# A change to a kernel

A Trainium2 kernel in raw Bass. Each change is traced through the code before it is run; then its result is given, and at the end why.

## The inputs

From the reference program:

~~~python
D_MODEL = 1024
BATCH = 1
SEQ = 512
DEPTH = 1
DEC_BATCH = 8
DEC_SEQ = 1
PAST_LEN = 4096
PAGE_SIZE = 128
H_A = 4
DK_A = 128
DV_A = 128
CONV_W = 4
H_B = 4
DK_B = 128
DV_B = 256
ROPE_BASE = 10000.0
CHUNK = 64
N_KEYS = 128
N_EXPERTS = N_KEYS * N_KEYS
PEER_HEADS = 8
PEER_DQ = 256
PEER_TOPK = 16
PEER_BLOCK = 128
EPS = 1e-6
QA = H_A * DK_A
VA = H_A * DV_A
QB = H_B * DK_B
VB = H_B * DV_B
CONV_CH = 2 * QA + VA
IN_SIZES = (CONV_CH, VA, H_A, H_A, QB, QB, VB, VB, D_MODEL, D_MODEL)
IN_DIM = CONV_CH + VA + 2 * H_A + 2 * QB + 2 * VB + 2 * D_MODEL
kernel_name = "hybrid_deltanet_retention_peer_step"
_drawn_inputs = setup_inputs
def setup_inputs(seed: int = 0) -> dict:
    key = jax.random.key(seed)
    ks = jax.random.split(key, 24)
    def nrm(k, shape, scale):
        return jax.random.normal(k, shape, jnp.float32) * scale
    dt = jnp.exp(jax.random.uniform(ks[9], (DEPTH, H_A), jnp.float32, math.log(1e-3), math.log(1e-1)))
    return {
        "x_prompt": nrm(ks[0], (BATCH, SEQ, D_MODEL), 1.0),
        "x_sample": nrm(ks[1], (DEC_BATCH, DEC_SEQ, D_MODEL), 1.0),
        "state_conv_a": nrm(ks[2], (DEPTH, DEC_BATCH, CONV_W - 1, CONV_CH), 1.0),
        "state_delta": nrm(ks[3], (DEPTH, DEC_BATCH, H_A, DK_A, DV_A), DK_A ** -0.5),
        "state_ret": nrm(ks[4], (DEPTH, DEC_BATCH, H_B, DK_B, DV_B), 0.5),
        "norm_mix": 1.0 + nrm(ks[5], (DEPTH, D_MODEL), 0.02),
        "w_in": nrm(ks[6], (DEPTH, D_MODEL, IN_DIM), D_MODEL ** -0.5),
        "conv_w": nrm(ks[7], (DEPTH, CONV_W, CONV_CH), CONV_W ** -0.5),
        "a_log": jnp.log(jax.random.uniform(ks[8], (DEPTH, H_A), jnp.float32, 1.0, 16.0)),
        "dt_bias": dt + jnp.log(-jnp.expm1(-dt)),
        "gn_a": 1.0 + nrm(ks[10], (DEPTH, DV_A), 0.02),
        "gn_b": 1.0 + nrm(ks[11], (DEPTH, DV_B), 0.02),
        "w_br_a": nrm(ks[12], (DEPTH, VA, D_MODEL), VA ** -0.5),
        "w_br_b": nrm(ks[13], (DEPTH, VB, D_MODEL), VB ** -0.5),
        "w_out": nrm(ks[14], (DEPTH, D_MODEL, D_MODEL), D_MODEL ** -0.5),
        "norm_ffn": 1.0 + nrm(ks[15], (DEPTH, D_MODEL), 0.02),
        "peer_wq": nrm(ks[16], (DEPTH, D_MODEL, PEER_HEADS * PEER_DQ), D_MODEL ** -0.5),
        "peer_keys": nrm(ks[17], (DEPTH, PEER_HEADS, 2, N_KEYS, PEER_DQ // 2), (PEER_DQ // 2) ** -0.5),
        "peer_u": nrm(ks[18], (DEPTH, N_EXPERTS, D_MODEL), D_MODEL ** -0.5),
        "peer_v": nrm(ks[19], (DEPTH, N_EXPERTS, D_MODEL), PEER_HEADS ** -0.5),
        "norm_final": 1.0 + nrm(ks[20], (D_MODEL,), 0.02),
    }
def setup_inputs(seed=0):
    import zlib
    import numpy as np
    out = dict(_drawn_inputs(seed))
    spreads = {}
    factors = {'gn_a': 30.494, 'gn_b': 33.738, 'norm_final': 25.67, 'norm_ffn': 13.162}
    for name, (base, spread) in spreads.items():
        noise = np.random.default_rng([zlib.crc32(name.encode()), seed]).standard_normal(out[name].shape)
        drawn = base * np.exp(spread * noise) if base else spread * noise
        out[name] = __import__('jax').numpy.asarray(drawn.astype(out[name].dtype))
    for name, factor in factors.items():
        out[name] = (out[name] * factor).astype(out[name].dtype)
    return out
~~~

## The kernel

This version passes the check below. Parts that the changes do not touch are left out, as marked.

~~~python
import numpy as np
from contextlib import ExitStack
import concourse.bass as bass
from concourse import mybir
F32 = mybir.dt.float32
F32R = mybir.dt.float32r
U32 = mybir.dt.uint32
ALU = mybir.AluOpType
ACT = mybir.ActivationFunctionType
AX = mybir.AxisListType
ds = bass.ds
P = 128
D = 1024
DC = D // P
NP_TOK = 512
NS = 8
T = NP_TOK + NS
HALF = T // 2
NT = 5
ROWS = [P, P, P, P, NS]
# ... lines 21 to 39 left out
NK = 128
PH = 8
TOPK = 16
GROUP = 32
STACK = 2 * GROUP + NS
HP = 2 * PH
WCOLS = 256
LEVELS = 7
HK = PH * TOPK
NE = NK * NK
PER_ROW = HK * NS // P
RING = 7
DEEP = 3
AHEAD = 5
BT = NP_TOK - P
WROW = D + BT
# ... lines 56 to 61 stand in the diff
COPIES = 64
COPY = NE // COPIES
COPY_FROM = {"proj_a": 0, "cv": 12, "dp": 18, "proj_b": 42, "branches": 53, "w_out": 57}
COPY_CHUNKS = {"proj_a": (2, 8), "proj_b": (4, 8), "branches": (4, 8)}
COPY_BEHIND = {"proj_a": 6, "proj_b": 7, "w_out": 7}
SIDE = 2 * H + 2 * DC
# ... lines 68 to 108 left out
def fence(eng, ins, sem, value):
    ins.then_inc(sem, 1)
    eng.wait_ge(sem, value)
class Own:
    def __init__(self, eng, sem):
        self.eng, self.sem, self.n = eng, sem, 0
    def fence(self, ins):
        self.n += 1
        fence(self.eng, ins, self.sem, self.n)
def begin(sp, loads, sem):
    for dst, src in loads:
        sp.dma_start(dst, src).then_inc(sem, 16)
def wait(eng, sem, value):
    if isinstance(value, int) and value <= 0:
        return
    eng.wait_ge(sem, value)
class Core:
    def __init__(self, nc, ctx):
        self.nc, self.ctx = nc, ctx
    def sb(self, name, shape, dt=F32, ctx=None, side=None):
        return (ctx or self.ctx).enter_context(self.nc.sbuf_tensor(name, shape, dt, side=side))
    def sem(self, name):
        self.sems.append(self.nc.alloc_semaphore(name=name))
        return self.sems[-1]
    def copy_values(self, sp, n):
        part = ds(n * COPY, COPY)
        sp.dma_start(self.value_rows[part, P:P + D], self.peer_uv[part, D:2 * D]).then_inc(self.values_copied, 16)
# ... lines 136 to 147 left out
def flat(t):
    return t[:, :, :].rearrange("p a b -> p (a b)")
@phase
def load_constants(k, a):
# ... lines 152 to 174 left out
    with nc.Block() as block:
        @block.sync
        def _(sp):
            sp.dma_start(k.square[:, :], a["c_square"]).then_inc(loaded, 16)
            sp.dma_start(vec_rows[0:DC, :], a["norm_mix"][0].rearrange("(c p) -> c p", p=P)).then_inc(loaded, 16)
            sp.dma_start(vec_rows[DC:2 * DC, :], a["norm_ffn"][0].rearrange("(c p) -> c p", p=P)).then_inc(loaded, 16)
            sp.dma_start(vec_rows[2 * DC:n_conv, :], a["conv_w"][0].rearrange("i (c p) -> (i c) p", p=P)).then_inc(loaded, 16)
            sp.dma_start(vec_rows[n_conv:n_conv + 1, :], a["gn_a"]).then_inc(loaded, 16)
            sp.dma_start(vec_rows[n_conv + 1:nvec, :], a["gn_b"][0].rearrange("(c p) -> c p", p=P)).then_inc(loaded, 16)
            sp.dma_start(k.a_neg[:, :], a["a_log"].to_broadcast([P, H])).then_inc(loaded, 16)
            sp.dma_start(k.dtb[:, :], a["dt_bias"].to_broadcast([P, H])).then_inc(loaded, 16)
# ... lines 186 to 202 left out
def first_norm(k, src, gain, hi, lo, load, extra):
    nc = k.nc
    with ExitStack() as ctx:
        sb = lambda n, s, dt=F32: k.sb("norm1_" + n, s, dt, ctx)
# ... lines 207 to 209 left out
        gain_loaded, stored, cleared, squared, rooted = (k.sem("norm1_" + n) for n in
            ("gain_loaded", "stored", "cleared", "squared", "rooted"))
        own_s, made, turned, hi_done, lo_done = (k.sem("norm1_" + n) for n in
# ... lines 213 to 215 left out
        with nc.Block() as block:
            @block.sync
            def _(sp):
                for t, r in enumerate(ROWS):
                    sp.dma_start(src[0:r, t, :], load[t]).then_inc(loaded[t], 16)
                    if t == 0:
                        sp.dma_start(gains_row[:, :], gain.to_broadcast([P, D])).then_inc(gain_loaded, 16)
# ... lines 223 to 226 left out
            def _(act):
# ... lines 228 to 233 left out
                def upper(t):
                    act.wait_ge(turned, t + 1)
                    act.activation(hi[:, :, tile(t)], x_ps(t), ACT.Copy).then_inc(hi_done, 1)
                act.wait_ge(cleared, 1)
# ... lines 238 to 243 left out
            def _(dve):
                own = Own(dve, own_s)
                def make(t):
# ... lines 247 to 249 left out
                    wait(dve, turned, t - 1)
                    dve.scalar_tensor_tensor(xn[0:r, t % 2, :], src[0:r, t, :], ms[0:r, t:t + 1], gains_row[0:r, :],
                                             ALU.mult, ALU.mult).then_inc(made, 1)
                def lower(t):
                    dve.wait_ge(hi_done, t + 1)
                    dve.tensor_tensor(lo[:, :, tile(t)], x_ps(t), hi[:, :, tile(t)].bitcast(F32),
                                      ALU.subtract).then_inc(lo_done, 1)
                dve.memset(ms[:, :], 0.0).then_inc(cleared, 1)
                dve.wait_ge(gain_loaded, 16)
# ... lines 259 to 280 left out
def stream(k, name, jobs, extra=(), first_raw=None, then=None, beside=(), follow_needs=(), late=()):
    nc = k.nc
    PARTS = 4
    with ExitStack() as ctx:
# ... lines 285 to 306 left out
        def chunks(eng, job, chunk0, go):
            first = int(chunk0 == 0)
# ... lines 309 to 315 left out
        with nc.Block() as block:
            @block.sync
            def _(sp):
                for job, chunk0, _r, _l in plan():
                    def load(i, b):
                        very_first = chunk0 == 0 and isinstance(i, int) and i == 0
                        if very_first and b == 0:
                            for n in range(PARTS if first_raw is None else 0):
                                sp.dma_start(raw[0][:, part(n), :], job.w[:, part(n), 0:WCOLS]).then_inc(w_first[n], 16)
                            return
                        sp.wait_ge(w_lo_done, chunk0 + 2 * i + b + 1)
                        sp.dma_start(raw[b][:, 0:job.kc, :],
                                     job.w[:, :, ds((2 * i + b) * WCOLS, WCOLS)]).then_inc(w_loaded[b], 16)
                        if very_first:
                            for n, ((dst, src), done) in enumerate(zip(extra, extra_done)):
                                if n not in late:
                                    sp.dma_start(dst, src).then_inc(done, 16)
                        elif copy_chunks[0] <= chunk0 + 2 * (0 if chunk0 else 1) and chunk0 < copy_chunks[1]:
                            k.copy_values(sp, copy_from + chunk0 - copy_chunks[0] + 2 * i + b)
# ... lines 335 to 347 left out
            def _(act):
# ... lines 349 to 352 left out
                gated = [job for job in jobs if job.gate is not None]
                def step(here, i, after):
                    job, chunk0, result0, least = here
                    for b in range(2):
                        for n in range(job.results):
# ... lines 358 to 363 left out
                            if job.gate is not None:
                                act.wait_ge(extra_done[gated.index(job)], 16)
# ... lines 366 to 368 left out
                            ps = k.pv[q % 2]
                            if job.turned:
                                act.activation(job.out(i, q), ps[:, :, 0:HALF], job.func).then_inc(taken, 1)
                            else:
                                act.activation(job.out(i, b, n), ps[0:ROWS[n], 0, 0:WCOLS], job.func).then_inc(taken, 1)
                plans = list(plan())
                for n in range(PARTS):
                    if first_raw is None:
                        act.wait_ge(w_first[n], 16)
                    act.activation(whi[0][:, part(n), :], raw[0][:, part(n), :], ACT.Copy).then_inc(first_hi, 1)
# ... lines 379 to 432 left out
            def _(pe):
                def products_of(job, chunk0, result0, i, b, n):
                    q = b * job.results + n
                    pe.wait_ge(taken, result0 - FREE_W + 2 * job.results * i + q + 1)
                    ps = k.pv[q % 2]
# ... lines 438 to 454 left out
                for job, chunk0, result0, least in plan():
                    first = int(chunk0 == 0)
# ... lines 457 to 467 left out
def mm3(pe, out, kc, left, lhi, llo, right, rhi, rlo, before=None):
    for c in range(kc):
        if before is not None:
            before(c)
        pe.matmul(out, left(llo, c), right(rhi, c), start=(c == 0), stop=False)
        pe.matmul(out, left(lhi, c), right(rlo, c), start=False, stop=False)
        ins = pe.matmul(out, left(lhi, c), right(rhi, c), start=False, stop=(c == kc - 1))
    return ins
class Side:
    def __init__(self, k, name, ctx):
        before = sum(list(SIDE_BESIDE.values())[:list(SIDE_BESIDE).index(name)])
# ... lines 479 to 483 left out
        sb = lambda n, s, dt=F32: [k.sb(f"{name}_{n}{b}", s, dt, ctx) for b in two]
        if not self.halves:
            return
        self.raw, self.w_hi, self.w_lo = sb("w_raw", [P, DC, P]), sb("w_hi", [P, DC, P], F32R), sb("w_lo", [P, DC, P], F32R)
        self.result = sb("result", [P, 1, T])
# ... lines 489 to 491 left out
    def load(self, sp, n):
        if n < len(self.tiles):
            wait(sp, self.split, n - 1)
            sp.dma_start(self.raw[n % 2][:, :, :],
                         columns(self.w, side_column(self.tiles[n]), P)).then_inc(self.loaded[n % 2], 16)
    def on_sync(self, sp, other_loads=None):
# ... lines 498 to 501 left out
        for n, tile in enumerate(self.tiles):
# ... lines 503 to 507 left out
            sp.dma_start(self.dram[:, tile:tile + 1, :], self.result[n % 2][:, :, :]).then_inc(self.stored[n % 2], 16)
        for b in range(2 if self.halves else 0):
            wait(sp, self.stored[b], 16 * ((len(self.tiles) + 1 - b) // 2))
    def on_gpsimd(self, pool):
        for n in range(len(self.tiles)):
            pool.wait_ge(self.rounded, n + 1)
            pool.tensor_tensor(self.w_lo[n % 2][:, :, :], self.raw[n % 2][:, :, :],
                               self.w_hi[n % 2][:, :, :].bitcast(F32), ALU.subtract).then_inc(self.split, 1)
    def quarters(self, pe, count):
        for _ in range(min(count, 2 * self.halves - self.quarter)):
# ... lines 518 to 521 left out
            if part == 0:
                pe.wait_ge(self.split, n + 1)
                wait(pe, self.taken, q - 1)
# ... lines 525 to 531 left out
    def round(self, act, n):
        if n < len(self.tiles):
            act.wait_ge(self.loaded[n % 2], 16 * (n // 2 + 1))
            wait(act, self.products, 2 * n - 2)
            act.activation(self.w_hi[n % 2][:, :, :], self.raw[n % 2][:, :, :], ACT.Copy).then_inc(self.rounded, 1)
    def on_scalar(self, act, first=0, last=None, open_=True):
# ... lines 538 to 542 left out
    def take(self, act, q):
        n, h = divmod(q, 2)
        act.wait_ge(self.products, q + 1)
        if h == 1:
            self.round(act, n + 2)
        wait(act, self.stored[n % 2], 16 * (n // 2))
        act.activation(self.result[n % 2][:, 0, h * HALF:(h + 1) * HALF], self.k.pb[6 + h][:, 0:HALF],
                       ACT.Copy).then_inc(self.taken, 1)
def side_column(tile):
    return COL_QK_B + tile * P if tile < 2 * H else COL_SEL_A + (tile - 2 * H) * P
def first_chunk(w, c0):
# ... lines 554 to 562 stand in the diff
        scores[TOPK * u + 8] = u + 1
        retrieve |= {TOPK * u + j: (u + 1, n) for n, j in enumerate((9, 11, 13, 15))}
        weight[TOPK * u + 17], normalise[TOPK * u + 18] = u + 1, u + 1
    scores |= {112: sample, 122: PH, 133: PH + 1}
    retrieve |= {b: (sample, n) for n, b in enumerate((113, 115, 117, 119))}
    retrieve |= {b: (PH, n) for n, b in enumerate((123, 125, 127, 129))}
    retrieve |= {b: (PH + 1, n) for n, b in enumerate((134, 136, 138, 140))}
    weight |= {121: sample, 131: PH, 142: PH + 1}
    normalise |= {122: sample, 132: PH}
    return retrieve, scores, weight, normalise
def columns(w, c0, n):
    return w.rearrange("(c p) n -> p c n", p=P)[:, :, c0:c0 + n]
# ... lines 575 to 581 left out
def small_projection(k, pre, hi, lo, beta, logd, early):
    nc = k.nc
    n = 2 * H
    with ExitStack() as ctx:
# ... lines 586 to 596 left out
        with nc.Block() as block:
            @block.sync
            def _(sp):
                side.on_sync(sp, lambda: begin(sp, early, early_loaded))
                wait(sp, early_loaded, 16 * len(early))
# ... lines 602 to 655 left out
def convolve(k, a, o, pre, k_tok, v_tok, st):
# ... lines 657 to 659 left out
    with ExitStack() as ctx:
# ... lines 661 to 677 left out
        with nc.Block() as block:
# ... lines 679 to 728 left out
            def _(dve):
# ... lines 730 to 759 left out
                for n in range(2 * H):
                    dve.wait_ge(spread, n + 1)
                    dve.scalar_tensor_tensor(pre[:, n, 0:T], pre[:, n, 0:T], DK ** -0.5 if n < H else 1.0,
                                             flat(k.pv[1 + n % 2])[:, 0:T], ALU.mult, ALU.mult).then_inc(normed, 1)
# ... lines 764 to 793 left out
def delta_solve(k, pre, k_tok, v_tok, beta, logd, masks, kept):
# ... lines 795 to 797 left out
    with ExitStack() as ctx:
        LT, X, XT, QK, kbg, gC = kept
        B = k.sb("B", [P, 2, H, P], F32, ctx)
# ... lines 801 to 810 left out
        b_done, y_mm, y_done, z_mm, x_done, scaled, kd_done = (k.sem("dp_" + n) for n in
# ... lines 812 to 985 left out
class StateUpdate:
# ... lines 987 to 993 left out
    def on_scalar(self, act, b):
        if b < NS:
            wait(act, self.outer, self.units * (b - 1))
            act.activation(self.key_of[0:STACK, b % 2, :], self.keys[0:STACK, :], ACT.Copy,
                           scale=self.k.whose8[0:STACK, b:b + 1]).then_inc(self.masked, 1)
# ... lines 999 to 1026 left out
        self.cleared, self.upper = k.sem(name + "_cleared"), k.sem(name + "_upper")
# ... lines 1028 to 1037 left out
def delta_finish(k, a, o, pre, k_tok, v_tok, beta, logd, gate, kept, hi, lo, early):
# ... lines 1039 to 1041 left out
    with ExitStack() as ctx:
        sb = lambda n, shape, dt=F32: k.sb("df_" + n, shape, dt, ctx)
# ... lines 1044 to 1051 left out
        sem = lambda n: k.sem("df_" + n)
# ... lines 1053 to 1055 left out
        own_s, e_done, kq_cleared, ready_q, ready_g, small, small_taken, states_mm, q_copied, dv_done, sample_out = (sem(n) for n in
            ("own", "e_done", "kq_cleared", "ready_q", "ready_g", "small", "small_taken", "states_mm", "q_copied", "dv_done",
             "sample_out"))
        early_loaded, cleared, squared, rooted, ready, turned, hi_done, lo_done, stacked = (sem(n) for n in
# ... lines 1060 to 1071 left out
        with nc.Block() as block:
# ... lines 1073 to 1165 left out
            def _(dve):
# ... lines 1167 to 1189 left out
                def scale(t):
# ... lines 1191 to 1198 left out
                def lower(t):
                    r = ROWS[t]
                    dve.wait_ge(hi_done, t + 1)
                    dve.scalar_tensor_tensor(lo[:, :, t * P:t * P + r], bank(turn_bank(t))[:, :, 0:r], k.gn_a,
                                             hi[:, :, t * P:t * P + r].bitcast(F32), ALU.mult, ALU.subtract).then_inc(lo_done, 1)
# ... lines 1204 to 1243 left out
            def _(act):
# ... lines 1245 to 1259 left out
                def upper(t):
                    r = ROWS[t]
                    act.wait_ge(turned, t + 1)
                    act.activation(hi[:, :, t * P:t * P + r], bank(turn_bank(t))[:, :, 0:r], ACT.Copy,
                                   scale=k.gn_a).then_inc(hi_done, 1)
# ... lines 1265 to 1303 left out
def retention(k, a, o, qk_b, v_b, kb_tok, S_sample, key_rows, value_rows, gate, hi, lo, early):
# ... lines 1305 to 1307 left out
    with ExitStack() as ctx:
# ... lines 1309 to 1322 left out
        qk_mm, a_done, own_s, os_mm, s_done, o_done, stored = (k.sem("rp_" + n) for n in
# ... lines 1324 to 1326 left out
        early_loaded, squared, rooted, ready, turned, hi_done, lo_done, cleared = (k.sem("gate_b_" + n) for n in
# ... lines 1328 to 1335 left out
        with nc.Block() as block:
# ... lines 1337 to 1349 left out
            def _(pe):
                def scores(t):
                    wait(pe, a_done, t)
# ... lines 1353 to 1356 left out
                def turn(j):
                    t, r = ORDER[j], ROWS[ORDER[j]]
                    pe.wait_ge(ready, j + 1)
                    for c in range(2):
                        wait(pe, lo_done, 2 * (j - 1) + c + 1)
# ... lines 1362 to 1410 left out
            def _(dve):
# ... lines 1412 to 1420 left out
                def scale(j):
# ... lines 1422 to 1429 left out
                def lower(j):
                    t, r = ORDER[j], ROWS[ORDER[j]]
                    for c in range(2):
                        dve.wait_ge(hi_done, 2 * j + c + 1)
                        dve.scalar_tensor_tensor(lo[:, c:DC:2, t * P:t * P + r], turn_ps(c, r), k.gn_b[:, c:c + 1],
                                                 hi[:, c:DC:2, t * P:t * P + r].bitcast(F32),
                                                 ALU.mult, ALU.subtract).then_inc(lo_done, 1)
# ... lines 1437 to 1441 left out
                dve.memset(ss[:, :, :], 0.0).then_inc(cleared, 1)
# ... lines 1443 to 1483 left out
            def _(act):
# ... lines 1485 to 1491 left out
                def upper(j):
                    t, r = ORDER[j], ROWS[ORDER[j]]
                    for c in range(2):
                        act.wait_ge(turned, 2 * j + c + 1)
                        act.activation(hi[:, c:DC:2, t * P:t * P + r], turn_ps(c, r), ACT.Copy,
                                       scale=k.gn_b[:, c:c + 1]).then_inc(hi_done, 1)
# ... lines 1498 to 1503 left out
                act.wait_ge(cleared, 1)
# ... lines 1505 to 1536 left out
def experts(k, a, o, x_hi, x_lo, x_first, h_store, again, q, keys, keysT, h_tok, gains_row, h_out, uv_row):
    nc = k.nc
    TILES = NT - 1
    UNITS = TILES * PH
    SAMPLE = UNITS
    SLOTS = TILES * HK + PER_ROW
    PAIRS = HK + PER_ROW
    LAST = TILES - 1
    order = [*range(HK), *range(HK * TILES, SLOTS), *range(HK, HK * TILES)]
    tiles = [0, TILES, *range(1, TILES)]
    ends = [p + 1 for p, n in enumerate(order) if p + 1 == SLOTS or order[p + 1] // HK != n // HK]
# ... lines 1548 to 1557 stand in the diff
    with ExitStack() as ctx:
        sb = lambda n, s, dt=F32: k.sb("ex_" + n, s, dt, ctx)
        w_raw = [sb(f"w_raw{b}", [P, DC, P]) for b in range(DEEP)]
        w_hi, w_lo = ([sb(f"{n}{b}", [P, DC, P], F32R) for b in range(DEEP)] for n in ("w_hi", "w_lo"))
        z_rows = sb("z_rows", [P, DEEP, BT])
        q_s = sb("q_s", [P, HP, PH * NS])
        spread = q_s[:, :, :].rearrange("p a b -> p (a b)")[:, 0:SPREADS * P].rearrange("p (n c) -> p n c", c=P)
        rest = sb("rest", [P, 2, NK])
        top, top_f, top_i = sb("top", [P, 2, TOPK]), sb("top_f", [P, 2, TOPK]), sb("top_i", [P, 2, TOPK], U32)
        cand, hot = sb("cand", [P, TOPK, TOPK]), sb("hot", [P, 2, TOPK, TOPK])
        sel, pick = sb("sel", [P, TOPK], U32), sb("pick", [P, 2, TOPK], U32)
        res = sb("res", [P, 2, TOPK])
        best = sb("best", [P, UNITS + 1, TOPK])
        gate = k.ret[:, SLOTS:SLOTS + (UNITS + 1) * TOPK].rearrange("p (u k) -> p u k", k=TOPK)
# ... lines 1572 to 1578 stand in the diff
        x_of = lambda t: x_first if t == 0 else x_rest[:, t - 1, :]
        v_rows = flat(uv_row)
        sem = lambda n: k.sem("ex_" + n)
# ... lines 1582 to 1589 stand in the diff
        h_loaded, stored = several("h_loaded", 2), several("stored", 2)
        summed, squared, rooted, ready = (sem(n) for n in ("summed", "squared", "rooted", "ready"))
        gain_loaded, x_out, x_in, sample_out, sample_in = (sem(n) for n in
            ("gain_loaded", "x_out", "x_in", "sample_out", "sample_in"))
        h_stored, norm_cleared, norm_squared, norm_rooted, x_made = (sem(n) for n in
            ("h_stored", "norm_cleared", "norm_squared", "norm_rooted", "x_made"))
        keys_turned, keys_done, x_turned, hi_done, lo_done = (sem(n) for n in
            ("keys_turned", "keys_done", "x_turned", "hi_done", "lo_done"))
# ... lines 1598 to 1604 stand in the diff
        def gate_of(n):
            return gate[:, n // TOPK, n % TOPK:n % TOPK + 1] if n < TILES * HK else gate_s[:, n % HK:n % HK + 1]
        def by_dve(i):
            return i not in (2, 3, 4)
        def lowered(eng, i):
            if by_dve(i):
                eng.wait_ge(split_v, sum(by_dve(m) for m in range(i + 1)))
# ... lines 1612 to 1622 stand in the diff
            eng.tensor_tensor(w_lo[b][:, :, :], w_raw[b][:, :, :], w_hi[b][:, :, :].bitcast(F32),
                              ALU.subtract).then_inc(split_v if by_dve(i) else split_p, 1)
        def row_used(eng, p):
            if p in by_vector:
                eng.wait_ge(vector_done, on_vector[p + 1])
            else:
                eng.wait_ge(v_done, on_tensor[p + 1])
        def value_at(b):
            first = PAIRS % RING * 2 * D
# ... lines 1632 to 1640 left out
        with nc.Block() as block:
            @block.sync
            def _(sp):
                def fetch(j):
                    t, r = tiles[j], ROWS[tiles[j]]
                    wait(sp, stored[j % 2], 16 * (j // 2))
                    sp.dma_start(fin[0:r, j % 2, :], h_store[t * P:t * P + r, :]).then_inc(h_loaded[j % 2], 16)
                def result(j):
                    t = tiles[j]
                    out = o["y_p"][0, t * P:(t + 1) * P, :] if t < TILES else o["y_s"][:, 0, :]
                    sp.wait_ge(ready, j + 1)
                    sp.dma_start(out, fin[0:ROWS[t], j % 2, :]).then_inc(stored[j % 2], 16)
# ... lines 1653 to 1662 stand in the diff
                    to = k.value_rows[b * P:(b + 1) * P, :]
                    sp.dma_start(to[:, 0:P], z_rows[:, b % DEEP, 0:P]).then_inc(z_stored[b % DEEP], 16)
                    sp.dma_start(to[:, P + D:WROW], z_rows[:, b % DEEP, P:BT]).then_inc(z_stored[b % DEEP], 16)
                load(0)
                load(1)
                for dst, src in h_out:
                    sp.dma_start(dst, src).then_inc(h_stored, 16)
                load(2)
                sp.wait_ge(h_stored, 32)
# ... lines 1672 to 1679 stand in the diff
                        sp.wait_ge(x_made, NT)
                        sp.dma_start(again["x"], x_of(TILES)[0:NS, :]).then_inc(x_out, 16)
                        sp.wait_ge(x_out, 16)
                    if i == 124:
                        sp.wait_ge(gated, place[SAMPLE] + 1)
                        sp.wait_ge(idx_ready, place[SAMPLE] + 1)
                        for name, x in (("eidx", eidx), ("gate", gate)):
                            per_head = again[name].rearrange("(b h j) c -> h b (j c)", b=NS, h=PH)
                            for h in range(PH):
                                sp.dma_start(per_head[h], x[h * NS:(h + 1) * NS, SAMPLE, :]).then_inc(sample_out, 16)
                    if i == 126:
                        sp.wait_ge(sample_out, 16 * 2 * PH)
                        sp.dma_start(eidx_s[:, :], again["eidx"]).then_inc(sample_in, 16)
                        sp.dma_start(gate_s[:, :], again["gate"]).then_inc(sample_in, 16)
                    if i == 12:
                        each = P // NS
# ... lines 1696 to 1706 stand in the diff
            @block.gpsimd
            def _(pool):
                def gather_pair(p):
                    n = order[p]
                    u = n // TOPK
                    if n % TOPK == 0 and u < SAMPLE:
                        pool.wait_ge(idx_ready, place[u] + 1)
                    if n % TOPK == 0 and u == SAMPLE:
                        pool.wait_ge(sample_in, 32)
                    if p == 0:
                        pool.wait_ge(keys_turned, HP // 4)
# ... lines 1718 to 1725 left out
                def gather_value(p):
                    n = order[p]
                    u = n // TOPK
                    if n % TOPK == 0:
                        pool.wait_ge(idx_ready, place[u] + 1)
# ... lines 1731 to 1738 left out
                    pool.indirect_dma_start(value_slot(p)[0], None, k.value_rows,
                                            bass.IndirectOffsetOnAxis(ap=eidx[:, u, n % TOPK:n % TOPK + 1], axis=0),
                                            element_offset=0 if n // HK == 1 else P).then_inc(value_loaded[b], 16)
# ... lines 1742 to 1745 left out
                for p in range(AHEAD, PAIRS):
                    gather_pair(p)
                pool.wait_ge(k.values_copied, 16 * COPIES)
                for b in range(DEEP):
                    pool.wait_ge(z_stored[b], 32 * len(range(b, NE // P, DEEP)))
                for p in range(PAIRS, SLOTS):
# ... lines 1752 to 1768 stand in the diff
                    wait(pe, s_free, j - 1)
                    for p in range(2):
                        out = score_bank(j)[0:r, p * NK:(p + 1) * NK]
                        if u == 0:
# ... lines 1773 to 1783 stand in the diff
                    ins.then_inc(s_mm, 1)
                def add_row(p):
                    t = order[p] // HK
                    r, j = ROWS[t], tiles.index(t)
                    begins = ends[j - 1]
                    first = all(m in by_vector for m in range(begins, p))
                    last = all(m in by_vector for m in range(p + 1, ends[j]))
                    if first and j >= 2:
# ... lines 1792 to 1811 left out
                def turn_tile(t):
                    r = ROWS[t]
                    pe.wait_ge(x_made, t + 1)
                    wait(pe, lo_done, t - 1)
# ... lines 1816 to 1826 left out
                for n in range(2):
                    lowered(pe, n)
                    ins = mm3(pe, k.pb[4][:, n * P:(n + 1) * P], DC, lambda x, c: x[:, c, :], w_hi[n], w_lo[n],
                              lambda x, c: x[:, c, 0:P], x_hi, x_lo)
                ins.then_inc(first_q, 1)
                turn_tile(2)
                pe.wait_ge(keys_done, HP // 4)
                scores(0)
                turn_tile(3)
# ... lines 1836 to 1854 stand in the diff
                        scores(u + 3)
            @block.scalar
            def _(act):
                def upper(i):
                    b = i % DEEP
                    act.wait_ge(w_loaded[b], 16 * (i // DEEP + 1))
# ... lines 1861 to 1873 stand in the diff
                    act.activation(z_rows[:, b % DEEP, :], k.pb[b % 2][:, 0:BT], ACT.Gelu).then_inc(z_made, 1)
                def weight(u):
                    r = rows(u)
                    act.wait_ge(idx_ready, place[u] + 1)
                    act.activation(gate[0:r, u, :], best[0:r, u, :], ACT.Exp, bias=shift[0:r, u:u + 1],
                                   accum_out=tot[0:r, u:u + 1]).then_inc(expd, 1)
                def row(p):
                    n = order[p]
                    c = coef[:, n:n + 1]
                    act.wait_ge(dotted, p + 1)
                    fence(act, act.activation(c, c, ACT.Gelu), weighed, 2 * p + 1)
                    if n < HK:
                        act.wait_ge(gated, place[n // TOPK] + 1)
                    else:
                        act.wait_ge(sample_in, 32)
                    fence(act, act.activation(c, c, ACT.Copy, scale=gate_of(n)), weighed, 2 * p + 2)
                    if n >= HK:
                        wait(act, v_done, on_tensor[p] - SPREADS + 1)
                        act.activation(spread[:, on_tensor[p] % SPREADS, 0:NS], k.whose, ACT.Copy,
                                       scale=c).then_inc(spread_done, 1)
# ... lines 1894 to 1900 stand in the diff
                    r = ROWS[t]
                    fence(act, act.activation(squares[0:r, :], h_tok[0:r, t, :], ACT.Square, scale=D ** -0.5,
                                              accum_out=norm_ms[0:r, t:t + 1]), norm_squared, t + 1)
                    act.activation(norm_ms[0:r, t:t + 1], norm_ms[0:r, t:t + 1], ACT.Sqrt,
                                   bias=k.eps[0:r, :]).then_inc(norm_rooted, 1)
                def keys_out(g):
                    act.wait_ge(keys_turned, g + 1)
                    act.activation(keysT[:, 4 * g:4 * g + 4, :].rearrange("p a b -> p (a b)"), k.pb[4 + g],
                                   ACT.Copy).then_inc(keys_done, 1)
                def upper_x(t):
                    act.wait_ge(x_turned, t + 1)
                    act.activation(x_hi[:, :, tile(t)], x_ps(t), ACT.Copy).then_inc(hi_done, 1)
# ... lines 1913 to 1927 left out
                act.activation(q[:, 0:2, 0:P], k.pb[4][:, 0:2 * P].rearrange("p (n t) -> p n t", n=2),
                               ACT.Copy).then_inc(first_taken, 1)
                upper_x(2)
                upper(2)
                upper_x(3)
                upper_x(4)
                act.wait_ge(cleared, 1)
                for i, (kind, n) in enumerate(blocks):
# ... lines 1936 to 1956 stand in the diff
                        root(add_at[p - 1])
                act.activation(unused[:, :], k.eps[:, :], ACT.Sqrt)
                root(NT - 1)
            @block.vector
            def _(dve):
                own = Own(dve, own_s)
                two = range(2)
                eights = (slice(0, 8), slice(8, 16))
                def scored(u):
                    return score_bank(place[u])[0:rows(u), :].rearrange("p (n c) -> p n c", n=2)
                def axes_first(u):
                    r, ps = rows(u), scored(u)
                    dve.wait_ge(s_mm, place[u] + 1)
# ... lines 1970 to 2013 left out
                def dot(p):
# ... lines 2015 to 2020 left out
                    dve.tensor_tensor_reduce(u, u, x, 1.0, 0.0, ALU.mult, ALU.add, coef[:, n:n + 1]).then_inc(dotted, 1)
                def add_vector(p):
# ... lines 2023 to 2025 left out
                    wait(dve, vector_done, on_vector[p])
# ... lines 2027 to 2033 left out
                def picked(p):
                    n, m = order[p], p - PAIRS
                    z = value_slot(p)[2]
                    dve.wait_ge(gated, place[n // TOPK] + 1)
# ... lines 2038 to 2040 left out
                    else:
                        wait(dve, v_done, on_tensor[p] - SPREADS + 1)
                        dve.scalar_tensor_tensor(spread[:, on_tensor[p] % SPREADS, :], z, gate_of(n), k.eye,
                                                 ALU.mult, ALU.mult).then_inc(diagonal, 1)
                def normalise(u):
                    r = rows(u)
                    dve.wait_ge(expd, place[u] + 1)
                    own.fence(dve.reciprocal(tot[0:r, u:u + 1], tot[0:r, u:u + 1]))
                    dve.tensor_scalar(gate[0:r, u, :], gate[0:r, u, :], tot[0:r, u:u + 1], None, ALU.mult).then_inc(gated, 1)
                def add(j):
                    r = ROWS[tiles[j]]
                    last = ends[j] - (VECTOR_LAST if j == NT - 1 else 0)
                    wait(dve, vector_done, on_vector[last])
# ... lines 2054 to 2060 left out
                    if j == NT - 1:
# ... lines 2062 to 2064 left out
                        dve.wait_ge(vector_done, on_vector[SLOTS])
# ... lines 2066 to 2068 left out
                def scale(j):
                    t, r = tiles[j], ROWS[tiles[j]]
                    dve.wait_ge(gain_loaded, 16)
# ... lines 2072 to 2088 left out
                dve.memset(q_s[:, :, :], 0.0).then_inc(cleared, 1)
                make_x(0)
                make_x(1)
                lower(dve, 0)
                lower_x(0)
                lower(dve, 1)
                make_x(2)
                lower_x(1)
                make_x(3)
                make_x(4)
                lower_x(2)
# ... lines 2100 to 2110 stand in the diff
                    if p == HK:
                        add(0)
                    if i in retrieve_at:
# ... lines 2114 to 2125 stand in the diff
                    if i in PARTS_AT and u + 2 < UNITS:
                        retrieve(u + 2, PARTS_AT.index(i))
                    if i == 15 and u + 2 < UNITS:
# ... lines 2129 to 2131 left out
                    if p - 4 in add_at:
                        scale(add_at[p - 4])
                add(NT - 1)
                scale(NT - 1)
def program(nc, a, o, h_store, side_dram, again, value_rows):
    w_in = a["w_in"][0]
    with ExitStack() as whole:
        k = Core(nc, whole)
        k.pv = [whole.enter_context(nc.psum_tensor(f"ps{n}", [P, 2, 512], F32)) for n in range(4)]
        k.pb = [k.pv[n // 2][:, n % 2, :] for n in range(8)]
        norm2 = ExitStack()
        load_constants(k, a)
        x_hi, x_lo = k.sb("x_hi", [P, DC, T], F32R), k.sb("x_lo", [P, DC, T], F32R)
# ... lines 2145 to 2147 left out
        with ExitStack() as c:
            x_tok = k.sb("x_tok", [P, NT, D], F32, c)
            first_norm(k, x_tok, a["norm_mix"], x_hi, x_lo,
                          load=[a["x_prompt"][0, t * P:(t + 1) * P, :] for t in range(4)] + [a["x_sample"][:, 0, :]],
# ... lines 2152 to 2219 left out
        x_first = k.sb("x_first", [P, D])
# ... lines 2221 to 2254 left out
~~~

## The check

Each version is built for the chip and then run in the instruction-level simulator with its race detector on. The run must end, and the outputs must be finite and agree with the reference within bounds. A version can fail by a data race, a semaphore race, a deadlock, NaN or inf, wrong values, a read of memory that it has not written, or a refusal by the build. The simulator fills memory that was never written with NaN and refuses most reads of bytes that still belong to an earlier tile.

## Change 1, to the kernel above

~~~diff
--- before.py
+++ after.py
@@ -56,6 +56,8 @@
 VALUE_SLOT = D + 2 * P
 VALUES = 10
 ROWS_FROM = 8
+FULL = 3
+QUERY_ROWS = [8 + 9 * n for n in range(2 * (PH - FULL) - 2)]
 SPREADS = 6
 PARTS_AT = (1, 4, 7, 10)
 VECTOR_LAST = 1
@@ -554,9 +556,10 @@
     return columns(w, c0, WCOLS)
 def expert_blocks():
     out, z = [("q", 0), ("q", 1)], iter(range(NE // P))
-    for u in range(PH - 1):
-        out += [("q", 2 * (u + 1) + j // 3) if j in (0, 3) else ("z", next(z)) for j in range(TOPK)]
-    return out + [("z", n) for n in z]
+    for u in range(1, PH):
+        kind = "q" if u < FULL else "first"
+        out += [(kind, 2 * u + j // 3) if j in (0, 3) else ("z", next(z)) for j in range(TOPK)]
+    return out + [("z", n) for n in z], [("rest", n) for n in range(2 * FULL, HP)]
 def unit_schedule(sample):
     retrieve, scores, weight, normalise = {}, {}, {1: 0}, {2: 0}
     for u in range(PH - 1):
@@ -1548,10 +1551,14 @@
     add_at = {ends[j] + 3: j for j in range(1, NT - 1)}
     turns = [*range(PH), SAMPLE, *range(PH, UNITS)]
     place = {x: j for j, x in enumerate(turns)}
-    blocks = expert_blocks()
+    blocks, later = expert_blocks()
+    B = len(blocks)
+    all_blocks = blocks + later
+    query_at = {PAIRS + m: B + 2 + n for n, m in enumerate(QUERY_ROWS)}
     rests = {HK + PER_ROW + 4 * m + 3 for m in range((SLOTS - PAIRS) // 4)}
     late = {PAIRS + m for m in range(12)} | {ends[3] + m for m in range(12)}
-    by_vector = {*range(HK), *(rests - late), *range(SLOTS - VECTOR_LAST, SLOTS)}
+    more = {PAIRS + m for m in range(12, QUERY_ROWS[-1] + 9) if m % TOPK in (5, 13)}
+    by_vector = {*range(HK), *(rests - late), *more, *range(SLOTS - VECTOR_LAST, SLOTS)}
     rows_upto = lambda p, kind: sum((m in by_vector) == kind for m in range(p))
     on_tensor, on_vector = ([rows_upto(p, kind) for p in range(SLOTS + 1)] for kind in (False, True))
     retrieve_at, scores_at, weight_at, normalise_at = unit_schedule(SAMPLE)
@@ -1572,7 +1579,7 @@
         shift, tot = sb("shift", [P, UNITS + 1]), sb("tot", [P, UNITS + 1])
         eidx = sb("eidx", [P, UNITS + 1, TOPK], U32)
         eidx_s, gate_s = sb("eidx_s", [P, PER_ROW], U32), sb("gate_s", [P, PER_ROW])
-        x_rep, gain = sb("x_rep", [P, D])[:, :], w_raw[1][:, :, :].rearrange("p c n -> p (c n)")
+        x_rep, gain = [sb("x_rep", [P, D])[:, :]] * 2
         coef = k.ret[:, 0:SLOTS]
         fin, ms, unused = sb("fin", [P, 2, D]), sb("ms", [P, NT]), sb("unused", [P, 1])
         x_rest = flat(q)[:, 4 * D:8 * D].rearrange("p (t d) -> p t d", d=D)
@@ -1582,8 +1589,8 @@
         several = lambda n, count: [k.sem(f"ex_{n}{b}") for b in range(count)]
         w_loaded, z_stored = several("w_loaded", DEEP), several("z_stored", DEEP)
         rounded, split_v, split_p, z_mm, z_made = (sem(n) for n in ("rounded", "split_v", "split_p", "z_mm", "z_made"))
-        q_mm, q_done, s_mm, s_free, own_s, idx_ready, expd, cleared, gated = (sem(n) for n in
-            ("q_mm", "q_done", "s_mm", "s_free", "own", "idx_ready", "expd", "cleared", "gated"))
+        q_mm, q_done, rest_mm, rest_done, s_mm, s_free, own_s, idx_ready, expd, cleared, gated = (sem(n) for n in
+            ("q_mm", "q_done", "rest_mm", "rest_done", "s_mm", "s_free", "own", "idx_ready", "expd", "cleared", "gated"))
         pair_loaded, value_loaded = several("pair_loaded", RING), several("value_loaded", VALUES)
         dotted, weighed, spread_done, diagonal, v_done, vector_done = (sem(n) for n in
             ("dotted", "weighed", "spread_done", "diagonal", "v_done", "vector_done"))
@@ -1598,7 +1605,8 @@
         first_q, first_taken = sem("first_q"), sem("first_taken")
         k.sems.append(k.values_copied)
         norm_ms, squares = sb("norm_ms", [P, NT]), uv_row[:, 3, 0:D]
-        tile = lambda t: slice(t * P, t * P + ROWS[t])
+        at_column = lambda t: t * P + (NS if 0 < t < TILES else 0) if t < TILES else P
+        tile = lambda t: slice(at_column(t), at_column(t) + ROWS[t])
         x_ps = lambda t: k.pv[t % 2].rearrange("p b (c t) -> p (b c) t", t=P)[:, :, 0:ROWS[t]]
         def rows(u):
             return P if u < SAMPLE else PH * NS
@@ -1612,11 +1620,13 @@
             else:
                 eng.wait_ge(split_p, sum(not by_dve(m) for m in range(i + 1)))
         def multiplied(eng, i):
-            kind, n = blocks[i]
+            kind, n = all_blocks[i]
             if kind == "z":
                 eng.wait_ge(z_mm, n + 1)
+            elif kind == "first":
+                eng.wait_ge(q_mm, n + 1)
             else:
-                eng.wait_ge(q_mm, 2 * n + 2)
+                eng.wait_ge(rest_mm, n + 1)
         def lower(eng, i):
             eng.wait_ge(rounded, i + 1)
             b = i % DEEP
@@ -1653,10 +1663,10 @@
                     if j + 2 < NT:
                         fetch(j + 2)
                 def load(i):
-                    kind, n = blocks[i]
+                    kind, n = all_blocks[i]
                     if i >= DEEP:
                         lowered(sp, i - DEEP)
-                    src = columns(a["peer_wq"][0], n * P, P) if kind == "q" else a["peer_ut"][n]
+                    src = a["peer_ut"][n] if kind == "z" else columns(a["peer_wq"][0], n * P, P)
                     sp.dma_start(w_raw[i % DEEP][:, :, :], src).then_inc(w_loaded[i % DEEP], 16)
                 def store(b):
                     sp.wait_ge(z_made, b + 1)
@@ -1672,8 +1682,7 @@
                 fetch(0)
                 fetch(1)
                 for i, (kind, n) in enumerate(blocks):
-                    if i + DEEP < len(blocks):
-                        load(i + DEEP)
+                    load(i + DEEP)
                     if i and blocks[i - 1][0] == "z":
                         store(blocks[i - 1][1])
                     if i == 8:
@@ -1696,11 +1705,14 @@
                         for b in range(NS):
                             sp.dma_start(x_rep[b * each:(b + 1) * each, :],
                                          again["x"][b:b + 1, :].to_broadcast([each, D])).then_inc(x_in, 16)
-                    if i == len(blocks) - 1:
-                        lowered(sp, len(blocks) - 2)
-                        sp.dma_start(gain, a["norm_final"].unsqueeze(0).to_broadcast([P, D])).then_inc(gain_loaded, 16)
                 store(blocks[-1][1])
-                for j in range(NT):
+                sp.wait_ge(dotted, PAIRS)
+                sp.dma_start(gain, a["norm_final"].unsqueeze(0).to_broadcast([P, D])).then_inc(gain_loaded, 16)
+                result(0)
+                result(1)
+                for i in range(B + DEEP, len(all_blocks)):
+                    load(i)
+                for j in range(2, NT):
                     result(j)
                 sp.wait_ge(stored[0], 16 * 3)
                 sp.wait_ge(stored[1], 16 * 2)
@@ -1752,17 +1764,21 @@
                     gather_value(p)
             @block.tensor
             def _(pe):
-                def queries(i, n):
+                def queries(i, kind, n):
                     lowered(pe, i)
-                    for h in range(2):
-                        wait(pe, q_done, 2 * n + h - 1)
-                        mm3(pe, k.pb[4 + h][:, 0:HALF], DC, lambda x, c: x[:, c, :], w_hi[i % DEEP], w_lo[i % DEEP],
-                            lambda x, c: x[:, c, h * HALF:(h + 1) * HALF], x_hi, x_lo).then_inc(q_mm, 1)
+                    if kind != "rest":
+                        wait(pe, q_done, n)
+                        mm3(pe, k.pb[4][:, 0:P + NS], DC, lambda x, c: x[:, c, :], w_hi[i % DEEP], w_lo[i % DEEP],
+                            lambda x, c: x[:, c, 0:P + NS], x_hi, x_lo).then_inc(q_mm, 1)
+                    if kind != "first":
+                        wait(pe, rest_done, n)
+                        mm3(pe, k.pb[5][:, 0:BT], DC, lambda x, c: x[:, c, :], w_hi[i % DEEP], w_lo[i % DEEP],
+                            lambda x, c: x[:, c, P + NS:T], x_hi, x_lo).then_inc(rest_mm, 1)
                 def activities(i, b):
                     lowered(pe, i)
                     wait(pe, z_made, b - 1)
                     mm3(pe, k.pb[b % 2][:, 0:BT], DC, lambda x, c: x[:, c, :], w_hi[i % DEEP], w_lo[i % DEEP],
-                        lambda x, c: x[:, c, P:NP_TOK], x_hi, x_lo).then_inc(z_mm, 1)
+                        lambda x, c: x[:, c, P + NS:T], x_hi, x_lo).then_inc(z_mm, 1)
                 def scores(u):
                     j, r = place[u], rows(u)
                     t, h = divmod(u, PH)
@@ -1773,11 +1789,11 @@
                             pe.wait_ge(first_taken, 1)
                         if u < SAMPLE:
                             if u:
-                                pe.wait_ge(q_done, 4 * h + 4)
+                                pe.wait_ge(q_done if t == 0 else rest_done, 2 * h + 2)
                             ins = pe.matmul(out, q[:, 2 * h + p, t * P:(t + 1) * P], keysT[:, 2 * h + p, :],
                                             start=True, stop=True)
                         else:
-                            pe.wait_ge(q_done, 2 * HP)
+                            pe.wait_ge(q_done, HP)
                             for h in range(PH):
                                 ins = pe.matmul(out, q_s[:, 2 * h + p, :], keysT[:, 2 * h + p, :],
                                                 start=(h == 0), stop=(h == PH - 1))
@@ -1836,19 +1852,23 @@
                 turn_tile(4)
                 pe.wait_ge(lo_done, NT)
                 for i, (kind, n) in enumerate(blocks):
-                    if kind == "q":
-                        queries(i, n)
+                    if kind == "z":
+                        activities(i, n)
                     else:
-                        activities(i, n)
+                        queries(i, kind, n)
                     if i in scores_at:
                         scores(scores_at[i])
                     if HK <= i - ROWS_FROM - 1 < PAIRS:
                         add_row(i - ROWS_FROM - 1)
-                for p in range(len(blocks) - ROWS_FROM - 1, PAIRS):
+                for p in range(B - ROWS_FROM - 1, PAIRS):
                     add_row(p)
                 scores(PH + 2)
+                for n, (kind, block) in enumerate(later[0:2]):
+                    queries(B + n, kind, block)
                 for p in range(PAIRS, SLOTS):
                     u, i = divmod(order[p], TOPK)
+                    if p in query_at:
+                        queries(query_at[p], *all_blocks[query_at[p]])
                     if p not in by_vector:
                         add_row(p)
                     if i == TOPK - 2 and u + 3 < UNITS:
@@ -1861,13 +1881,14 @@
                     if i >= DEEP:
                         multiplied(act, i - DEEP)
                     act.activation(w_hi[b][:, :, :], w_raw[b][:, :, :], ACT.Copy).then_inc(rounded, 1)
-                def take(n, h):
-                    act.wait_ge(q_mm, 2 * n + h + 1)
-                    ps = k.pb[4 + h]
-                    if h:
-                        act.activation(q_s[:, n, n // 2 * NS:(n // 2 + 1) * NS], ps[:, HALF - NS:HALF], ACT.Copy)
-                    end = min((h + 1) * HALF, NP_TOK)
-                    act.activation(q[:, n, h * HALF:end], ps[:, 0:end - h * HALF], ACT.Copy).then_inc(q_done, 1)
+                def take(kind, n):
+                    if kind != "rest":
+                        act.wait_ge(q_mm, n + 1)
+                        act.activation(q_s[:, n, n // 2 * NS:(n // 2 + 1) * NS], k.pb[4][:, P:P + NS], ACT.Copy)
+                        act.activation(q[:, n, 0:P], k.pb[4][:, 0:P], ACT.Copy).then_inc(q_done, 1)
+                    if kind != "first":
+                        act.wait_ge(rest_mm, n + 1)
+                        act.activation(q[:, n, P:NP_TOK], k.pb[5][:, 0:BT], ACT.Copy).then_inc(rest_done, 1)
                 def activate(b):
                     act.wait_ge(z_mm, b + 1)
                     wait(act, z_stored[b % DEEP], 32 * (b // DEEP))
@@ -1894,7 +1915,7 @@
                 def root(j):
                     t, r = tiles[j], ROWS[tiles[j]]
                     act.wait_ge(summed, j + 1)
-                    fence(act, act.activation(flat(k.pv[2])[0:r, :], fin[0:r, j % 2, :], ACT.Square, scale=D ** -0.5,
+                    fence(act, act.activation(x_first[0:r, :], fin[0:r, j % 2, :], ACT.Square, scale=D ** -0.5,
                                               accum_out=ms[0:r, t:t + 1]), squared, j + 1)
                     act.activation(ms[0:r, t:t + 1], ms[0:r, t:t + 1], ACT.Sqrt, bias=k.eps[0:r, :]).then_inc(rooted, 1)
                 def square(t):
@@ -1936,21 +1957,26 @@
                     if i and blocks[i - 1][0] == "z":
                         activate(blocks[i - 1][1])
                     elif i:
-                        take(blocks[i - 1][1], 0)
-                        take(blocks[i - 1][1], 1)
-                    if i and i + 2 < len(blocks):
+                        take(*blocks[i - 1])
+                    if i:
                         upper(i + 2)
                     if 0 <= i - ROWS_FROM < PAIRS:
                         row(i - ROWS_FROM)
                     if i in weight_at:
                         weight(weight_at[i])
                 activate(NE // P - 1)
-                for p in range(len(blocks) - ROWS_FROM, PAIRS):
+                for p in range(B - ROWS_FROM, PAIRS):
                     row(p)
                 root(0)
+                take(*later[0])
                 root(1)
+                take(*later[1])
                 for p in range(PAIRS, SLOTS):
                     u, i = divmod(order[p], TOPK)
+                    if p + 6 in query_at:
+                        upper(query_at[p + 6])
+                    if p - 2 in query_at:
+                        take(*all_blocks[query_at[p - 2]])
                     if i == 13 and u + 2 < UNITS:
                         weight(u + 2)
                     if p - 1 in add_at and add_at[p - 1] > 1:
@@ -2100,11 +2126,11 @@
                 lower_x(3)
                 lower_x(4)
                 retrieve(0)
-                for i in range(len(blocks)):
+                for i in range(B):
                     p = i - ROWS_FROM
                     if 0 <= p < PAIRS:
                         dot(p)
-                    if 5 <= i + 2 < len(blocks) and by_dve(i + 2):
+                    if i + 2 >= 5:
                         lower(dve, i + 2)
                     if 0 < p <= HK:
                         add_vector(p - 1)
@@ -2114,12 +2140,14 @@
                         retrieve(*retrieve_at[i])
                     if i in normalise_at:
                         normalise(normalise_at[i])
-                for p in range(len(blocks) - ROWS_FROM, PAIRS):
+                for p in range(B - ROWS_FROM, PAIRS):
                     dot(p)
                 scale(0)
                 normalise(PH + 1)
                 for p in range(PAIRS, SLOTS):
                     u, i = divmod(order[p], TOPK)
+                    if p + 4 in query_at:
+                        lower(dve, query_at[p + 4])
                     picked(p)
                     if p - 1 in by_vector and p - 1 >= PAIRS:
                         add_vector(p - 1)
~~~

### Trace

1. Hunks in order.
- Constants: `FULL = 3`, `QUERY_ROWS` = 8, 17, ..., 71 (8 values).
- `expert_blocks`: kinds "q", "first", "z", plus a second list of "rest" for n = 6..15.
- Schedule: `B`, `all_blocks`, `query_at`, and `more` added to `by_vector`.
- `gain` moves from `w_raw[1]` to `x_rep`.
- Semaphores `rest_mm`, `rest_done` are added.
- `tile` is remapped in `x_hi`/`x_lo`.
- `multiplied` and `load` cover new kinds.
- SP: loads run to 146, gain loads after `dotted`, then results 0 and 1, loads 147..153, results 2..4.
- PE: `queries` splits over pb[4] (136 columns) and pb[5] (384). `activities` reads 136:520. `scores` has new waits. Later queries are added.
- ACT: `take` is split, `root` squares into `x_first`, and `upper`/`take` run in the late loop.
- DVE: `lower` runs to 145, then 146..153 in the late loop.

2. Counts. HK = 128, PER_ROW = 8, PAIRS = 136, SLOTS = 520. Blocks: 2 + 7*16 + 30 = 144 as before, so B = 144. Positions 0, 1 and u = 1, 2 give "q" n = 0..5; u = 3..7 give "first" n = 6..15. "rest" n = 6..15 are blocks 144..153. `query_at` = {144: 146, 153: 147, 162: 148, ..., 207: 153}. Every n gets one token-0/sample part and one rest part.

3. Does the column map cover x exactly? `at_column` gives tile 0 at 0, samples at 128, tiles 1..3 at 136, 264, 392, ending at 520. The slices 0:136 and 136:520 match it, and `upper_x` uses `tile`. The body of `lower_x` is left out, so its use of `tile` is not seen. Widths 136 and 384 fp32 each fit one 512-word bank.

4. Semaphore values. `q_mm` rises once per n in 0..15, and so does `rest_mm`: "q" blocks supply 1..6, later blocks 7..16. PE `wait(pe, q_done, n)` proves take n-1 has emptied pb[4]; `rest_done` does the same for pb[5]. In `multiplied`, a "q" block waits `rest_mm`, its second and last group; "first" waits `q_mm`. Both name the last reader of that weight slot.
For n = 0 there is no wait. pb[4] earlier held the first-query result, closed by `first_taken` in `scores(0)`, ahead of queries on PE; the keys in pb[4] and pb[5] are closed by `keys_done`.

5. `q_s` is written from `k.pb[4][:, P:P + NS]` on ACT just before the `q_done` activation; ACT is strict FIFO. The sample scores wait `q_done` >= 16, reached only after n = 15. `spread` aliases `q_s`, but "rest" takes never write `q_s`, so the late takes cannot damage it.

6. Weight ring. `load(i + DEEP)` reaches 146 at i = 143. ACT `upper(i + 2)` covers 3..145, with 0..2 before the loop (upper(2) printed, 0 and 1 left out). DVE `lower` covers 5..145. Late uppers occur at p = 138, 147, 156, ..., 201; lowers at 140, 149, ..., 203; queries at 144, ..., 207; takes at 146, ..., 209. Each `load` waits the lowering three blocks back, and that lowering waits `rounded`, so both raw readers are done. `w_lo` of 147 is written after `rounded` >= 148, which follows `multiplied(144)` = `rest_mm` >= 7.

7. Gain over `x_rep`: is a dot still reading? `sp.wait_ge(dotted, PAIRS)` needs all 136 dots, and sample dots are among them. SP first stores block 127, which needs `z_made` 128 from ACT's `activate(NE // P - 1)`, and that does not need gain. DVE `scale(0)` waits `gain_loaded`, after its last dot. No cycle.

8. Can the boundary deadlock? PE: `scores(10)` needs `rest_done` >= 6, present. queries(144) needs `rest_done` >= 6 and lowered 144, done by DVE at i = 142. queries(145) needs `rest_done` >= 7, from ACT `take(*later[0])` after `root(0)`; `summed` 1 comes from add(0) at i = 136. ACT `root(1)` needs add(1) at DVE p = 139. There picked(139) wants `v_done` >= 11-6+1 = 6, and PE has 8 from rows 128..135. `take(*later[1])` then needs queries(145), already enabled. This closes.

9. SP holds load(147) behind `result(1)`, so behind `scale(1)` at DVE p = 143 (139 + 4). DVE reaching 143 needs ACT's upper(146) at p = 138, whose load was issued earlier, and `v_done` >= 10, which PE reaches with rows 136 and 137 after queries(145). ACT asks for weights 147 only at p = 147, and DVE for its rounding at 149. Neither lies before 143 on DVE, so the suspected loop is absent.

10. Scores deadlines. scores(11) at p = 150 needs `rest_done` 8, from later[1]. scores(12) at 166 needs 10: queries at 144 and 153, takes at 146 and 155. scores(13) at 182 needs 12: takes 164, 173. scores(14) at 198 needs 14: takes 182, 191. scores(15) at 214 needs 16: takes 200, 209. ACT at 209 needs weight(14), p = 213, only afterwards, and the PE query at 207 needs DVE at 203. DVE's retrieve(15) starts at p = 217. Units 16 up find the count complete.

11. `root` into `x_first`: who still reads it? Tile-0 dots do, but ACT passed `dotted` >= 136 in row(135) before `root(0)`. PE's transpose of tile 0 ended before `upper_x(0)`. `x_out` reads `x_of(TILES)`, inside q. Successive roots are fenced. Moving it frees pb[4] and pb[5]; earlier roots wrote pv[2] through the whole late phase, so accumulators there would already have been overwritten. `score_bank` itself is left out.

12. q aliases `x_rest` in heads 8..15. "first" n = 8 is taken at about i = 51, as early as the old take, well after the i = 8 `x_out` wait; the rest writes come later still. Columns P:512 and 0:P are disjoint, so late takes do not touch unit 0..7 operands.

13. `more`: offsets 13, 21, ..., 77, rows 149..213, never 3 mod 4 and outside `late` (136..147 and 392..403). PE skips them by `p not in by_vector`; DVE runs `add_vector(p - 1)`; `row_used`, `on_tensor`, `on_vector`, `first`, `last` all derive from the set. The first vector row of tile 1 moves from 151 to 149. Bodies of `add_vector` and part of `picked` are left out, but the printed waits are counted generically. The `fin` slot it may need is refetched after result(0), before load(147).

14. Space: `gain` needs no new bytes and two semaphores are added. ACT writes SBUF and reads PSUM, both legal.

15. No fault was found. The riskiest new access is the late pb[5] write and its weight ring around p = 136..155, closed by `wait(pe, rest_done, n)` and `multiplied`'s `rest_mm`. Second is gain over `x_rep`, closed by `sp.wait_ge(dotted, PAIRS)`. The forecast is a pass, with residual doubt on left-out bodies that depend on `tile` and vector rows.

Verdict before the run: it passes the check (chance of passing: 85 in 100).

### Result

The version passed the check. It also gave the right result on a Trainium2 chip.

## Why change 1 passed

A near version deadlocked:

~~~text
DeadlockException: Deadlock detected!
simulate(): machine quiescent with 19 timeline(s) still parked — deadlock:
  Core 0: DVE waits for ACT, ACT waits for DVE.
  The program has branches, so an instruction said to be still to come may never run.
  Core 0: DVE is stuck at I-19992 (TensorTensor, kernel.py:1633): ex_rounded (Sem107) is 146 and must be >= 147. ACT I-18310 (Activation, kernel.py:1883) would add 1, but comes 5 instructions after I-18301, where ACT is stuck; 6 more instructions would add to it.
  Core 0: ACT is stuc
~~~

From that version to this one:

~~~diff
--- before.py
+++ after.py
@@ -58,5 +58,5 @@
 ROWS_FROM = 8
 FULL = 3
-QUERY_ROWS = [5 + 9 * n for n in range(2 * (PH - FULL) - 2)]
+QUERY_ROWS = [8 + 9 * n for n in range(2 * (PH - FULL) - 2)]
 SPREADS = 6
 PARTS_AT = (1, 4, 7, 10)
~~~

The tightest place is the first late query block, 146. ACT must pass `root(1)` before its late loop, and `root(1)` waits `summed`, which DVE's `add(1)` supplies at p = 139 (`ends[1] + 3`). DVE runs `lower(dve, query_at[p + 4])`, which waits `rounded` >= 147. ACT supplies that only with `upper(query_at[p + 6])` inside the loop. With `QUERY_ROWS` starting at 8, `query_at[144]` is 146: DVE lowers it at p = 140, after `add(1)`, and ACT rounds it at p = 138, after `root(1)`.

In the near version the list starts at 5, so the row is 141. DVE wants block 146 at p = 137, before `add(1)`. ACT's `upper(146)` would fall at p = 135, but its loop starts at `PAIRS` = 136, so that call is never emitted. The message fits both: `ex_rounded` is 146 and must be >= 147. One named and six further instructions would add to it, seven where eight late blocks exist. ACT's own wait is cut off; it is likely `root(1)`. A start of 6 or 7 would emit the call yet keep the cycle (not run). The rule comes from the code: a wait met only by an instruction queued behind a wait for something the waiter does only after its own wait never ends.

The trace in hindsight. The forecast was right. Steps 6, 8 and 9 carried it: step 6 placed the uppers at 138 and the lowers at 140, and step 8 placed `add(1)` at 139 ahead of `root(1)`. The trace never joined these into the binding margin: the lower at 140 must follow `add(1)` at 139, one row apart, and 138 must not fall below 136. It named `pb[5]` and the gain instead. Steps 3, 11 and 13 rested partly on left-out bodies (`lower_x`, `score_bank`, `add_vector`); the pass supports them for this version.

To carry over. When work is put into two engines' late loops at fixed offsets, check that each offset's first trip lies inside its loop, and that the consumer's wait comes after whatever the producer needs from that consumer before entering the loop.
